# A change to a kernel

A Trainium2 kernel in Tile. Each change is traced through the code before it is run; then its result is given, and at the end why.

## The inputs

From the reference program:

~~~python
D_MODEL = 1024
BATCH = 1
SEQ = 512
DEPTH = 2
PLE_DIM = 256
HEAD_DIM = 64
SB_WIDTH = D_MODEL // 4
SB_HEADS = SB_WIDTH // HEAD_DIM
MLA_WIDTH = D_MODEL // 2
MLA_HEADS = MLA_WIDTH // HEAD_DIM
MLA_NOPE_DIM = 64
MLA_ROPE_DIM = 32
MLA_V_DIM = HEAD_DIM
MLA_Q_RANK = 384
MLA_KV_RANK = 256
CONV_WIDTH = D_MODEL // 4
CONV_K = 3
MIX_WIDTH = SB_WIDTH + MLA_WIDTH + CONV_WIDTH
IN_SIZES = (SB_WIDTH, SB_WIDTH, SB_WIDTH,
            MLA_Q_RANK, MLA_KV_RANK, MLA_ROPE_DIM,
            CONV_WIDTH, CONV_WIDTH, CONV_WIDTH)
IN_WIDTH = sum(IN_SIZES)
D_FF = 2816
Q_BLOCK = 128
ROPE_BASE = 10000.0
EPS = 1e-6
NEG_INF = -1e30
kernel_name = "hybrid_sb_mla_shortconv_macaron"
_drawn_inputs = setup_inputs
def setup_inputs(seed: int = 0) -> dict:
    key = jax.random.key(seed)
    ks = iter(jax.random.split(key, 32))
    def dense(shape, fan_in):
        return jax.random.normal(next(ks), shape, jnp.float32) * fan_in ** -0.5
    def gain(dim):
        return 1.0 + 0.05 * jax.random.normal(next(ks), (DEPTH, dim), jnp.float32)
    x = jax.random.normal(next(ks), (BATCH, SEQ, D_MODEL), jnp.float32)
    p = jax.random.normal(next(ks), (DEPTH, BATCH, SEQ, PLE_DIM), jnp.float32)
    offsets = jax.random.randint(next(ks), (BATCH, 1), 0, 1024, dtype=jnp.int32)
    positions = offsets + jnp.arange(SEQ, dtype=jnp.int32)[None, :]
    return {
        "x": x, "p": p, "positions": positions,
        "g_ffn1_pre": gain(D_MODEL),
        "w1_gate": dense((DEPTH, D_MODEL, D_FF), D_MODEL),
        "w1_up": dense((DEPTH, D_MODEL, D_FF), D_MODEL),
        "w1_down": dense((DEPTH, D_FF, D_MODEL), D_FF),
        "g_ffn1_post": gain(D_MODEL),
        "g_mix_pre": gain(D_MODEL),
        "w_in": dense((DEPTH, D_MODEL, IN_WIDTH), D_MODEL),
        "g_mla_q": gain(MLA_Q_RANK),
        "w_mla_uq": dense((DEPTH, MLA_Q_RANK, MLA_HEADS * (MLA_NOPE_DIM + MLA_ROPE_DIM)), MLA_Q_RANK),
        "g_mla_kv": gain(MLA_KV_RANK),
        "w_mla_ukv": dense((DEPTH, MLA_KV_RANK, MLA_HEADS * (MLA_NOPE_DIM + MLA_V_DIM)), MLA_KV_RANK),
        "w_conv": dense((DEPTH, CONV_K, CONV_WIDTH), CONV_K),
        "w_out": dense((DEPTH, MIX_WIDTH, D_MODEL), MIX_WIDTH),
        "g_mix_post": gain(D_MODEL),
        "g_ffn2_pre": gain(D_MODEL),
        "w2_gate": dense((DEPTH, D_MODEL, D_FF), D_MODEL),
        "w2_up": dense((DEPTH, D_MODEL, D_FF), D_MODEL),
        "w2_down": dense((DEPTH, D_FF, D_MODEL), D_FF),
        "g_ffn2_post": gain(D_MODEL),
        "g_ple_pre": gain(D_MODEL),
        "w_ple_gate": dense((DEPTH, D_MODEL, D_MODEL), D_MODEL),
        "w_ple_proj": dense((DEPTH, PLE_DIM, D_MODEL), PLE_DIM),
        "g_ple_post": gain(D_MODEL),
    }
def setup_inputs(seed=0):
    import zlib
    import numpy as np
    out = dict(_drawn_inputs(seed))
    spreads = {}
    factors = {'g_mla_q': 7.994, 'g_mla_kv': 5.278, 'g_ffn2_post': 2.95, 'g_ple_pre': 3.971}
    for name, (base, spread) in spreads.items():
        noise = np.random.default_rng([zlib.crc32(name.encode()), seed]).standard_normal(out[name].shape)
        drawn = base * np.exp(spread * noise) if base else spread * noise
        out[name] = __import__('jax').numpy.asarray(drawn.astype(out[name].dtype))
    for name, factor in factors.items():
        out[name] = (out[name] * factor).astype(out[name].dtype)
    return out
~~~

## The kernel

This version passes the check below. Lines that stand in the diff are not repeated here, as marked.

~~~python
import math
from contextlib import ExitStack
import numpy as np
import concourse.bass as bass
import concourse.tile as tile
from concourse import mybir
from concourse._compat import with_exitstack
F32 = mybir.dt.float32
F32R = mybir.dt.float32r
I32 = mybir.dt.int32
AF = mybir.ActivationFunctionType
ALU = mybir.AluOpType
PSUM = bass.MemoryType.PSUM
P = 128
S = 512
D = 1024
DEPTH = 2
NK = D // P
DFF = 2816
NF = DFF // P
TB = S // P
# ... lines 22 to 37 stand in the diff
    ("ffn1_pre", 8), ("ffn1_post", 8), ("mix_pre", 8), ("mix_post", 8),
    ("ffn2_pre", 8), ("ffn2_post", 8), ("ple_pre", 8), ("ple_post", 8),
    ("mla_q", 3), ("mla_kv", 2), ("conv", 6),
):
    G_COLS[_name] = _n
    _n += _w
G_N = _n
C_ID, C_MS, C_MM, C_TRI, C_ONE, C_COL = 0, 128, 256, 384, 512, 640
C_N = 644
_TWO_PI = 2 * math.pi
def _centered(v):
    return v - _TWO_PI * round(v / _TWO_PI)
def _constants():
    c = np.zeros((P, C_N), np.float32)
    i = np.arange(P)
    c[:, C_ID:C_ID + P] = np.eye(P)
    c[:, C_MS:C_MS + P] = np.where(i[:, None] >= i[None, :], NEG, 0.0)
    c[:, C_MM:C_MM + P] = np.where(i[None, :] > i[:, None], NEG, 0.0)
    c[:, C_TRI:C_TRI + P] = np.where(i[:, None] >= i[None, :], -1.0, 0.0)
    c[:, C_ONE:C_ONE + P] = -1.0
    c[:, C_COL] = (10000.0 ** (-(i % 16) / 16.0)).astype(np.float32)
    c[:, C_COL + 1] = np.where(i % 32 < 16, -1.0, 1.0)
    c[:, C_COL + 2] = math.pi / 2
    c[:, C_COL + 3] = 1.0
    return c
@with_exitstack
def hybrid_trunk(ctx: ExitStack, tc: tile.TileContext, a: dict, out: bass.AP):
    nc = tc.nc
    V, A, T, G = nc.vector, nc.scalar, nc.tensor, nc.gpsimd
    cst = ctx.enter_context(tc.tile_pool(name="cst", bufs=1))
    wp = ctx.enter_context(tc.tile_pool(name="wp", bufs=WBUFS))
    sp = ctx.enter_context(tc.tile_pool(name="sp", bufs=1))
    tp = ctx.enter_context(tc.tile_pool(name="tp", bufs=3))
    ps = ctx.enter_context(tc.tile_pool(name="ps", bufs=1, space=PSUM))
    def slot(dt=F32, name="s", tag="s"):
        return sp.tile([P, S], dt, tag=tag, name=name, bufs=SLOTS[tag])
    def aslot(dt=F32, name="a"):
        return slot(dt, name, "a")
    turn, dense = [0], [DENSE]
    def bank(name="ps", tag=None):
        if tag is None:
            tag = dense[0][turn[0] % len(dense[0])]
            turn[0] += 1
        return ps.tile([P, S], F32, tag=tag, name=name, bufs=BANKS[tag])
    def f(ap):
        return ap.bitcast(F32)
    def split(src, tag="s"):
        h, lo = slot(F32R, "h", tag), slot(F32R, "l", tag)
        A.copy(out=h, in_=src)
        V.tensor_tensor(out=lo, in0=src, in1=f(h), op=ALU.subtract)
        return h, lo
    x = [cst.tile([P, S], F32, name=f"x{k}") for k in range(NK)]
    for k in range(NK):
        nc.sync.dma_start(out=x[k], in_=a["x"][:, k, :])
    gains = cst.tile([P, DEPTH, G_N], F32, name="gains")
    nc.scalar.dma_start(out=gains, in_=a["small"])
    con = cst.tile([P, 4], F32, name="con")
    nc.scalar.dma_start(out=con, in_=a["const"][:, C_COL:C_COL + 4])
    ones_col = con[:, 3:4]
    ident = cst.tile([P, P], F32, name="ident")
    nc.scalar.dma_start(out=ident, in_=a["const"][:, C_ID:C_ID + P])
    tri = slot(name="tri")
    nc.scalar.dma_start(out=tri, in_=a["const"][:, C_MS:C_MS + 4 * P])
    conr = cst.tile([P, 5 * P], F32R, name="conr")
    A.copy(out=conr[:, 0:P], in_=ident)
    A.copy(out=conr[:, P:5 * P], in_=tri)
    ident_r = conr[:, C_ID:C_ID + P]
    masks_r = conr[:, C_MS:C_MS + P]
    maskm_r = conr[:, C_MM:C_MM + P]
    ntri_r = conr[:, C_TRI:C_TRI + P]
    nones_r = conr[:, C_ONE:C_ONE + P]
    half = cst.tile([P, DEPTH, 2, 8], F32, name="half")
    for l in range(DEPTH):
        for i, n in enumerate(("ffn1_post", "ffn2_post")):
            V.tensor_scalar(out=half[:, l, i, :], in0=gains[:, l, G_COLS[n]:G_COLS[n] + 8],
                            scalar1=0.5, scalar2=None, op0=ALU.mult)
# ... lines 114 to 162 stand in the diff
    class Squares:
        def __init__(self):
            self.acc, self.last, self.n = None, None, 0
        def add(self, src):
            sq = slot(name="sq")
            A.activation(out=sq, in_=src, func=AF.Square)
            if self.last is not None:
                if self.acc is None:
                    self.acc = self.last
                else:
                    G.tensor_tensor(out=self.acc, in0=self.acc, in1=self.last, op=ALU.add)
            self.last = sq
        def tiles(self):
            return [self.acc, self.last]
    def norm_in(l, name, update=None):
        hs, ls = [], []
        sq = Squares()
        if update is not None:
            update(0)
        for k in range(NK):
            g = gain(l, name, k)
            h, lo = slot(F32R, "xh"), slot(F32R, "xl")
            A.activation(out=h, in_=x[k], func=AF.Copy, scale=g)
            if update is not None and k + 1 < NK:
                update(k + 1)
            V.scalar_tensor_tensor(out=lo, in0=x[k], scalar=g, in1=f(h), op0=ALU.mult, op1=ALU.subtract)
            hs.append(h)
            ls.append(lo)
            sq.add(x[k])
        rt, rbp = rstd(sq.tiles(), D)
        rb = slot(name="rb")
        A.copy(out=rb, in_=rbp)
        return hs, ls, rt, rb
    def post(ys, sq, gcol, nxt):
        _, rbp = rstd(sq.tiles(), D)
        rb = slot(name="rbs")
        A.copy(out=rb, in_=rbp)
        def update(k):
            t = slot(name="t")
            if k % 2:
                G.tensor_tensor(out=t, in0=ys[k], in1=rb, op=ALU.mult)
            else:
                V.tensor_tensor(out=t, in0=ys[k], in1=rb if k else rbp, op=ALU.mult)
            V.scalar_tensor_tensor(out=x[k], in0=t, scalar=gcol(k), in1=x[k], op0=ALU.mult, op1=ALU.add)
            if nxt is None:
                nc.sync.dma_start(out=out[:, k, :], in_=x[k])
        if nxt is None:
            for k in range(NK):
                update(k)
            return None
        return norm_in(*nxt, update=update)
    def evac_y(m, o, sq):
        y = slot(name="y")
        sq.add(o)
        if m == NK - 1:
            A.copy(out=y, in_=o)
        else:
            V.tensor_copy(out=y, in_=o)
        return y
    def ffn(l, idx, state, nxt, before_post=None, early=None):
        xh, xl, rt, rb = state
        hid = []
        for m in range(NF):
            if m == 2 and early is not None:
# ... lines 227 to 250 stand in the diff
    def trig():
        posi = slot(I32, "posi")
        nc.scalar.dma_start(out=posi, in_=a["positions"].to_broadcast([P, S]))
        inv = con[:, 0:1]
        sign = con[:, 1:2]
        hpi = con[:, 2:3]
        M35, M23 = 1.5 * 2.0**35, 1.5 * 2.0**23
        c1 = round(_TWO_PI * 1024) / 1024
        c2 = _TWO_PI - c1
        t1, t0 = _centered(2.0**22), _centered(2.0**12)
        t1a, t0a = round(t1 * 1024) / 1024, round(t0 * 1024) / 1024
        def ts(o, i, s1, op0, s2=None, op1=ALU.bypass):
            V.tensor_scalar(out=o, in0=i, scalar1=s1, scalar2=s2, op0=op0, op1=op1)
        def fma(o, i, s, j):
            V.scalar_tensor_tensor(out=o, in0=i, scalar=s, in1=j, op0=ALU.mult, op1=ALU.add)
        ang, a1, a0, m1, m0, sm, n, r = (slot(name=q) for q in ("ang", "a1", "a0", "m1", "m0", "sm", "nn", "r"))
        V.tensor_copy(out=ang, in_=posi)
        ts(ang, ang, inv, ALU.mult)
        ts(a1, ang, M35, ALU.add, M35, ALU.subtract)
        V.tensor_tensor(out=a0, in0=ang, in1=a1, op=ALU.subtract)
        ts(m1, a1, 2.0**-22, ALU.mult, M23, ALU.add)
        ts(m1, m1, M23, ALU.subtract)
        ts(a1, a1, 2.0**-12, ALU.mult)
        fma(m0, m1, -1024.0, a1)
        ts(sm, m1, t1a, ALU.mult)
        fma(sm, m0, t0a, sm)
        V.tensor_tensor(out=n, in0=sm, in1=a0, op=ALU.add)
        ts(n, n, 1 / _TWO_PI, ALU.mult, M23, ALU.add)
        ts(n, n, M23, ALU.subtract)
        fma(r, n, -c1, sm)
        V.tensor_tensor(out=r, in0=r, in1=a0, op=ALU.add)
        fma(r, n, -c2, r)
        fma(r, m1, t1 - t1a, r)
        fma(r, m0, t0 - t0a, r)
        ts(n, r, 1 / _TWO_PI, ALU.mult, M23, ALU.add)
        ts(n, n, M23, ALU.subtract)
        fma(r, n, -c1, r)
        fma(r, n, -c2, r)
        lim = float(np.nextafter(np.float32(math.pi), np.float32(0)))
        ts(r, r, lim, ALU.min, -lim, ALU.max)
        A.activation(out=sin, in_=r, func=AF.Sin, scale=sign)
        V.scalar_tensor_tensor(out=r, in0=r, scalar=-1.0, in1=r, op0=ALU.mult, op1=ALU.max)
        A.activation(out=cos, in_=r, func=AF.Sin, scale=-1.0, bias=hpi)
    swap = [(i + 16) % 32 for i in range(32)]
    def sb_head(h, q, k, v, mix):
        pr, r0 = h // 2, 64 * (h % 2)
        rows = slice(r0, r0 + 64)
        qh, ql = q[pr]
        kh, kl = k[pr]
        vh, vl = v
        groups = (((1, 0), (3, 384)), ((2, 0),), ((0, 0),))
        widths = (512, 256, 512)
        where, zj = {}, {}
        sph, spl, wh, wl, z = [], [], [], [], []
        def scores(n):
            z.append(bank("z", "z"))
            for j, c0 in groups[n]:
                where[j] = (n, c0)
                zj[j] = z[n][:, c0:c0 + S - j * P]
                ks = slice(j * P, (j + 1) * P)
                qs = slice(j * P, S)
                T.matmul(zj[j][:, 0:P], ident_r, masks_r, start=c0 == 0, stop=False, skip_group_check=True)
                T.matmul(zj[j], kh[rows, ks], qh[rows, qs], start=False, stop=False, skip_group_check=True)
                T.matmul(zj[j], kh[rows, ks], ql[rows, qs], start=False, stop=False, skip_group_check=True)
                T.matmul(zj[j], kl[rows, ks], qh[rows, qs], start=False, stop=True, skip_group_check=True)
# ... lines 316 to 328 stand in the diff
            for j, _ in groups[n]:
                for j2 in range(j, TB):
                    b, c0 = where[j2]
                    w = S - j2 * P
                    lhs = ntri_r if j2 == j else nones_r
                    o = zj[j][:, (j2 - j) * P:]
                    for t in (sph, spl):
                        T.matmul(o, lhs, t[b][:, c0:c0 + w], start=False, stop=True, skip_group_check=True)
        def weights(n):
            w = widths[n]
            e, hh, ll = aslot(name="w"), aslot(F32R, "wh"), aslot(F32R, "wl")
            A.activation(out=e[:, :w], in_=z[n][:, :w], func=AF.Exp)
            A.copy(out=hh[:, :w], in_=e[:, :w])
            G.tensor_tensor(out=ll[:, :w], in0=e[:, :w], in1=f(hh[:, :w]), op=ALU.subtract)
            wh.append(hh)
            wl.append(ll)
        scores(0)
        scores(1)
        softplus(0)
        softplus(1)
        scores(2)
        after(0)
        after(1)
        softplus(2)
        weights(0)
        weights(1)
        after(2)
        weights(2)
        pv(wh, wl, where, vh, vl, pr, rows, mix)
    def pv(wh, wl, where, vh, vl, pr, rows, mix):
        o = bank("pv", "v")
        for j in range(TB):
            bnk, c0 = where[j]
            w = S - j * P
            vc = slice(pr * P, (pr + 1) * P)
            mm3(o[:, j * P:], vh[j][:, vc], vl[j][:, vc], wh[bnk][:, c0:c0 + w], wl[bnk][:, c0:c0 + w],
                j == 0, j == TB - 1)
        mh, ml = mix
        A.copy(out=mh[rows], in_=o[rows])
        V.tensor_tensor(out=ml[rows], in0=o[rows], in1=f(mh[rows]), op=ALU.subtract)
    MSCALE = 96.0**-0.5
    def mla_head(q, k, vh, vl, pr, rows, mix):
        qh, ql = q
        kh, kl = k
        groups = (((3, 0),), ((2, 0), (0, 384)), ((1, 0),))
        col = {3: 0, 2: 1, 0: 2, 1: 3}
# ... lines 375 to 380 stand in the diff
            cs = slice(c_0, c_0 + len(grp))
            for i, c0 in grp:
                w = (i + 1) * P
                o = s[:, c0:c0 + w]
                prob[i] = es[:, c0:c0 + w]
                t = slice(i * P, (i + 1) * P)
                T.matmul(o[:, w - P:], ident_r, maskm_r, start=c0 == 0, stop=False, skip_group_check=True)
                T.matmul(o, qh[0:96, t], kh[0:96, 0:w], start=False, stop=False, skip_group_check=True)
                T.matmul(o, qh[0:96, t], kl[0:96, 0:w], start=False, stop=False, skip_group_check=True)
                T.matmul(o, ql[0:96, t], kh[0:96, 0:w], start=False, stop=True, skip_group_check=True)
                V.tensor_reduce(out=mx[:, col[i]:col[i] + 1], in_=o, axis=mybir.AxisListType.X, op=ALU.max)
            V.tensor_scalar(out=mx[:, cs], in0=mx[:, cs], scalar1=-MSCALE, scalar2=None, op0=ALU.mult)
            for i, c0 in grp:
                c = col[i]
                A.activation(out=prob[i], in_=s[:, c0:c0 + (i + 1) * P], func=AF.Exp,
# ... lines 396 to 402 stand in the diff
        for n, grp in enumerate(tgroups):
            pt = bank("pt", "s")
            for j, c0 in grp:
# ... lines 406 to 412 stand in the diff
            V.tensor_tensor(out=ll[:, :w], in0=pt[:, :w], in1=f(hh[:, :w]), op=ALU.subtract)
            wh.append(hh)
            wl.append(ll)
        pv(wh, wl, where, vh, vl, pr, rows, mix)
    def mixer(l, state, nxt):
# ... lines 418 to 427 stand in the diff
            V.tensor_tensor(out=c, in0=o, in1=r, op=ALU.mult)
            return c
        def latent(ms, name):
            hs, sqs = [], []
            for j, m in enumerate(ms):
                c = scaled(in_tile(m), rb)
                g = gain(l, name, j)
                h, lo = slot(F32R, "ch"), slot(F32R, "cl")
                A.activation(out=h, in_=c, func=AF.Copy, scale=g)
                V.scalar_tensor_tensor(out=lo, in0=c, scalar=g, in1=f(h), op0=ALU.mult, op1=ALU.subtract)
                hs.append((h, lo))
                q = slot(name="sq")
                A.activation(out=q, in_=c, func=AF.Square)
# ... lines 441 to 465 stand in the diff
        vsh, vsl = ([slot(F32R, n).rearrange("p (b c) -> p b c", b=2) for _ in range(2)] for n in ("vsh", "vsl"))
        vh = [vsh[b // 2][:, b % 2] for b in range(TB)]
        vl = [vsl[b // 2][:, b % 2] for b in range(TB)]
        krt = tp.tile([P, TB, 32], F32, tag="krt", name="krt", bufs=1)
        for b in range(TB):
            o = vt[b]
            r = rt[:, b:b + 1]
            A.activation(out=vh[b], in_=o[:, 0:256], func=AF.Copy, scale=r)
# ... lines 474 to 496 stand in the diff
            u, y, b = slot(name="u"), slot(name="cy"), slot(name="cb")
            V.tensor_tensor(out=u, in0=in_tile(11 + j), in1=rb, op=ALU.mult)
            G.tensor_tensor(out=u, in0=u, in1=c, op=ALU.mult)
            V.tensor_scalar(out=y, in0=u, scalar1=gain(l, "conv", 3 * j + 2), scalar2=None, op0=ALU.mult)
            for i in (1, 0):
                n = 2 - i
                V.scalar_tensor_tensor(out=y[:, n:], in0=u[:, :S - n], scalar=gain(l, "conv", 3 * j + i),
                                       in1=y[:, n:], op0=ALU.mult, op1=ALU.add)
            V.tensor_tensor(out=b, in0=in_tile(13 + j), in1=rb, op=ALU.mult)
            G.tensor_tensor(out=y, in0=y, in1=b, op=ALU.mult)
# ... lines 507 to 513 stand in the diff
                ckv.extend(hs)
                norms["kt"], norms["k"] = latent_norm(sq, 256)
            else:
                hs, sq = latent((2, 3, 4), "mla_q")
                cq.extend(hs)
                _, norms["q"] = latent_norm(sq, 384)
        def values(_):
            wv = load_w(a["ukv_v"][l], 2, 512)
            for b in range(TB):
                o = bank("vm")
                vmh, vml = slot(F32R, "vmh"), slot(F32R, "vml")
# ... lines 525 to 533 stand in the diff
                vm.append((vmh, vml))
# ... lines 535 to 543 stand in the diff
            V.tensor_tensor(out=qs, in0=qs, in1=sin, op=ALU.mult)
            rope[g] = qr, qs
        heads = {}
        def project(pr):
# ... lines 548 to 595 stand in the diff
        for j in range(2):
            t = aslot(name="p")
            nc.sync.dma_start(out=t, in_=a["p"][l, :, j])
# ... lines 599 to 608 stand in the diff
        return proj
    def ple(l, state, proj, nxt):
# ... lines 611 to 620 stand in the diff
            V.tensor_tensor(out=y, in0=proj[m], in1=g1, op=ALU.mult)
            sq.add(y)
            ys.append(y)
        return post(ys, sq, lambda k: gain(l, "ple_post", k), nxt)
    cos = cst.tile([P, S], F32, name="cos")
    sin = cst.tile([P, S], F32, name="sin")
    state = norm_in(0, "ffn1_pre")
    for l in range(DEPTH):
        state, _ = ffn(l, 0, state, (l, "mix_pre"), early=None if l else trig)
        state = mixer(l, state, (l, "ffn2_pre"))
        state, proj = ffn(l, 1, state, (l, "ple_pre"), before_post=lambda: ple_proj(l))
        state = ple(l, state, proj, (l + 1, "ffn1_pre") if l + 1 < DEPTH else None)
def _tiles(w):
    l, kk, mm = w.shape
    return w.reshape(l, kk // P, P, mm // P, P).transpose(0, 3, 2, 1, 4)
def _layout(i):
    L = DEPTH
    a = {}
    a["x"] = i["x"][0].T.reshape(NK, P, S).transpose(1, 0, 2)
    a["p"] = i["p"][:, 0].transpose(0, 2, 1).reshape(L, 2, P, S).transpose(0, 2, 1, 3)
    a["positions"] = i["positions"]
    for n in (1, 2):
        a[f"w{n}_gu"] = np.stack([_tiles(i[f"w{n}_gate"]), _tiles(i[f"w{n}_up"])], axis=2)
        a[f"w{n}_down"] = _tiles(i[f"w{n}_down"])
    w = i["w_in"]
    a["win_f"] = _tiles(np.concatenate(
        [w[:, :, 1152:1408], w[:, :, 768:1152], w[:, :, 0:512], w[:, :, 1696:2208], w[:, :, 1440:1696]], axis=2))
# ... lines 648 to 661 stand in the diff
    a["const"] = _constants()
    return {k: np.ascontiguousarray(v) for k, v in a.items()}
def kernel(**inputs):
    import concourse.bacc as bacc
    from concourse.bass_utils import run_bass_kernel_spmd
    arrays = _layout({k: np.asarray(v) for k, v in inputs.items()})
    nc = bacc.Bacc("TRN2", target_bir_lowering=False, num_devices=1)
    aps = {
        k: nc.dram_tensor(f"in_{k}", v.shape, mybir.dt.from_np(v.dtype), kind="ExternalInput").ap()
        for k, v in arrays.items()
    }
    out = nc.dram_tensor("out", (P, NK, S), F32, kind="ExternalOutput").ap()
    with tile.TileContext(nc) as tc:
        hybrid_trunk(tc, aps, out)
    r = run_bass_kernel_spmd(nc, [{f"in_{k}": v for k, v in arrays.items()}], core_ids=[0])
    y = r.results[0]["out"]
    return np.ascontiguousarray(y.transpose(1, 0, 2).reshape(D, S).T)[None]
~~~

## The check

Each version is built for the chip and then run in the instruction-level simulator with its race detector on. The run must end, and the outputs must be finite and agree with the reference within bounds. A version can fail by a data race, a semaphore race, a deadlock, NaN or inf, wrong values, a read of memory that it has not written, or a refusal by the build. The simulator fills memory that was never written with NaN and refuses most reads of bytes that still belong to an earlier tile. Tile gives a tile its slot at its first write; tiles of one tag take their slots in the order in which the code first writes them, while other ready work may be reordered; a deadlock over slots is found when the kernel is built.

## Change 1, to the kernel above

~~~diff
--- before.py
+++ after.py
@@ -22,16 +22,16 @@
 EPS = 1e-6
 NEG = -(2.0**100)
 HEADS = 8
-WBUFS, RAWBUFS = 3, 2
-SLOTS = {"a": 24, "s": 51}
-WMAX = 1024
-HID_A = 9
-BANKS = {"z": 3, "s": 2, "v": 1, "d": 2}
-DENSE = "zsdzsdzv"
-DENSE_MIX = "sd"
-KEY_TILES = 3
-MIX_ORDER = "s0 s1 s2 s3 lk lq v0 r0 p0 m0 m1 c0 p1 m2 m3 c1 r1 p2 m4 m5 p3 m6 m7"
-DOWN_CHUNKS = ((0, 8), (8, 15), (15, 22))
+WBUFS, RAWBUFS = 6, 2
+SLOTS = {"a": 22, "m": 16, "s": 37}
+HID_TAGS = "m" * 8 + "a" * 8 + "s" * 6
+BANKS = {"z": 3, "s": 2, "v": 1, "d": 1, "f": 1}
+DENSE = "zsdzfsz"
+DENSE_MIX = "sdsf"
+KEY_TILES = 4
+MIX_ORDER = "s0 s1 s2 s3 c0 c1 lk lq k0 r0 p0 v0 p1 m0 f0 m1 f1 r1 p2 m2 f2 m3 f3 p3 m4 f4 m5 f5 m6 f6 m7 f7"
+DOWN_CHUNKS = ((0, 8), (8, 16), (16, 22))
+OUT_ORDER = (0, 1, 6, 7, 2, 3, 4, 5)
 G_COLS = {}
 _n = 0
 for _name, _w in (
@@ -114,49 +114,52 @@
     def gain(l, name, k):
         c = G_COLS[name] + k
         return gains[:, l, c:c + 1]
-    def load_w(src, *dims):
-        n = math.prod(dims)
-        assert n <= WMAX
-        raw = wp.tile([P, n], F32, tag="raw", name="raw", padded_shape=[P, WMAX], bufs=RAWBUFS)
+    def load_w(src, slabs, cols):
+        assert slabs * cols <= 2 * S
+        def tile_(dt, tag, n, width, **kw):
+            t = wp.tile([P, n * cols], dt, tag=tag, name=tag, padded_shape=[P, width], **kw)
+            return t.rearrange("p (a b) -> p a b", a=n)
+        raw = tile_(F32, "raw", slabs, 2 * S, bufs=RAWBUFS)
         nc.sync.dma_start(out=raw, in_=src)
-        h = wp.tile([P, n], F32R, tag="wh", name="wh", padded_shape=[P, WMAX])
-        lo = wp.tile([P, n], F32R, tag="wl", name="wl", padded_shape=[P, WMAX])
-        A.copy(out=h, in_=raw)
-        V.tensor_tensor(out=lo, in0=raw, in1=f(h), op=ALU.subtract)
-        if len(dims) == 2:
-            r = lambda t: t.rearrange("p (a b) -> p a b", a=dims[0])
-        else:
-            r = lambda t: t.rearrange("p (a b c) -> p a b c", a=dims[0], b=dims[1])
-        return r(h), r(lo)
+        per = S // cols
+        out = []
+        for k0 in range(0, slabs, per):
+            n = min(per, slabs - k0)
+            h, lo = tile_(F32R, "wh", n, S), tile_(F32R, "wl", n, S)
+            A.copy(out=h, in_=raw[:, k0:k0 + n])
+            V.tensor_tensor(out=lo, in0=raw[:, k0:k0 + n], in1=f(h), op=ALU.subtract)
+            out += [(h[:, k], lo[:, k]) for k in range(n)]
+        return out
     def mm3(o, wh, wl, xh, xl, start, stop):
         T.matmul(o, wh, xh, start=start, stop=False)
         T.matmul(o, wh, xl, start=False, stop=False)
         T.matmul(o, wl, xh, start=False, stop=stop)
     def rsqrt_cols(o, v4, inv_d):
-        c = 0.703952253
+        c0, c1 = 0.703952253, 2.38924456
+        a = 0.375 * c0**5
+        lam = a**-2
         t = lambda n, dt=F32: tp.tile([P, TB], dt, tag=n, name=n)
-        v, ti, y0, q, w, y1 = t("r_v"), t("r_t", I32), t("r_y0", I32), t("r_q"), t("r_w"), t("r_y1")
-        V.tensor_scalar(out=v, in0=v4, scalar1=inv_d, scalar2=EPS, op0=ALU.mult, op1=ALU.add)
-        V.tensor_scalar(out=ti, in0=v.bitcast(I32), scalar1=1, scalar2=None, op0=ALU.logical_shift_right)
-        V.tensor_scalar(out=y0, in0=ti, scalar1=-1.0, scalar2=float(0x5F1FFFF9), op0=ALU.mult, op1=ALU.add)
+        v, y0, q, z, w = t("r_v"), t("r_y0", I32), t("r_q"), t("r_z"), t("r_w")
+        V.tensor_scalar(out=v, in0=v4, scalar1=inv_d * lam, scalar2=EPS * lam, op0=ALU.mult, op1=ALU.add)
+        V.tensor_scalar(out=y0, in0=v.bitcast(I32), scalar1=-0.5, scalar2=float(0x5F1FFFF9 - 2**31),
+                        op0=ALU.mult, op1=ALU.add)
         y = f(y0)
-        V.tensor_tensor(out=q, in0=y, in1=y, op=ALU.mult)
-        V.tensor_tensor(out=q, in0=q, in1=v, op=ALU.mult)
-        V.scalar_tensor_tensor(out=y1, in0=q, scalar=2.38924456, in1=y, op0=ALU.subtract, op1=ALU.mult)
-        V.tensor_tensor(out=q, in0=y1, in1=y1, op=ALU.mult)
-        V.scalar_tensor_tensor(out=q, in0=q, scalar=c * c, in1=v, op0=ALU.mult, op1=ALU.mult)
-        V.tensor_scalar(out=w, in0=q, scalar1=-0.375 * c, scalar2=1.25 * c, op0=ALU.mult, op1=ALU.add)
-        V.tensor_tensor(out=w, in0=w, in1=q, op=ALU.mult)
-        V.scalar_tensor_tensor(out=o, in0=w, scalar=-1.875 * c, in1=y1, op0=ALU.add, op1=ALU.mult)
-    def rstd(sqs, dim):
-        st = bank("st", "d")[:, 0:TB]
+        V.tensor_tensor(out=q, in0=v, in1=y, op=ALU.mult)
+        V.tensor_tensor(out=q, in0=q, in1=y, op=ALU.mult)
+        V.scalar_tensor_tensor(out=z, in0=q, scalar=c1, in1=y, op0=ALU.subtract, op1=ALU.mult)
+        V.tensor_tensor(out=q, in0=v, in1=z, op=ALU.mult)
+        V.tensor_tensor(out=q, in0=q, in1=z, op=ALU.mult)
+        V.scalar_tensor_tensor(out=w, in0=q, scalar=-1.25 / (0.375 * c0**2), in1=q, op0=ALU.add, op1=ALU.mult)
+        V.scalar_tensor_tensor(out=o, in0=w, scalar=1.875 / (0.375 * c0**4), in1=z, op0=ALU.add, op1=ALU.mult)
+    def rstd(sqs, dim, tag="v"):
+        st = bank("st", tag)[:, 0:TB]
         for i, sq in enumerate(sqs):
             for b in range(TB):
                 T.matmul(st[:, b:b + 1], sq[:, b * P:(b + 1) * P], ones_col,
                          start=(i == 0 and b == 0), stop=(i == len(sqs) - 1), skip_group_check=True)
         rt = tp.tile([P, TB], F32, tag="rt", name="rt", bufs=4)
         rsqrt_cols(rt, st, 1.0 / dim)
-        rb = bank("rb", "d")
+        rb = bank("rb", tag)
         for b in range(TB):
             T.transpose(rb[:, b * P:(b + 1) * P], rt[:, b:b + 1].to_broadcast([P, P]), ident)
         return rt, rb
@@ -227,24 +230,24 @@
                 early()
             o = []
             for j in range(2):
-                wh, wl = load_w(a[f"w{idx + 1}_gu"][l, m, j], NK, P)
+                w = load_w(a[f"w{idx + 1}_gu"][l, m, j], NK, P)
                 b = bank()
                 for k in range(NK):
-                    mm3(b, wh[:, k], wl[:, k], xh[k], xl[k], k == 0, k == NK - 1)
+                    mm3(b, *w[k], xh[k], xl[k], k == 0, k == NK - 1)
                 o.append(b)
             g1, u1 = slot(name="g1"), slot(name="u1")
             V.tensor_tensor(out=g1, in0=o[0], in1=rb, op=ALU.mult)
             A.activation(out=g1, in_=g1, func=AF.Silu)
             V.tensor_tensor(out=u1, in0=o[1], in1=rb, op=ALU.mult)
             V.tensor_tensor(out=u1, in0=g1, in1=u1, op=ALU.mult)
-            hid.append(split(u1, "a" if m < HID_A else "s"))
+            hid.append(split(u1, HID_TAGS[m]))
         sq, ys = Squares(), []
         for m in range(NK):
             o = bank()
             for k0, k1 in DOWN_CHUNKS:
-                wh, wl = load_w(a[f"w{idx + 1}_down"][l, m, :, k0:k1, :], k1 - k0, P)
+                w = load_w(a[f"w{idx + 1}_down"][l, m, :, k0:k1, :], k1 - k0, P)
                 for k in range(k0, k1):
-                    mm3(o, wh[:, k - k0], wl[:, k - k0], *hid[k], k == 0, k == NF - 1)
+                    mm3(o, *w[k - k0], *hid[k], k == 0, k == NF - 1)
             ys.append(evac_y(m, o, sq))
         extra = before_post() if before_post else None
         return post(ys, sq, lambda k: half[:, l, idx, k:k + 1], nxt), extra
@@ -316,13 +319,14 @@
         def softplus(n):
             w = widths[n]
             e, s_, hh, ll = aslot(name="e"), aslot(name="s_"), aslot(F32R, "sph"), aslot(F32R, "spl")
-            A.activation(out=e[:, :w], in_=z[n][:, :w], func=AF.Abs)
+            V.tensor_scalar(out=e[:, :w].bitcast(I32), in0=z[n][:, :w].bitcast(I32), scalar1=0x7FFFFFFF,
+                            scalar2=None, op0=ALU.bitwise_and)
             A.activation(out=e[:, :w], in_=e[:, :w], func=AF.Exp, scale=-1.0)
             A.activation(out=e[:, :w], in_=e[:, :w], func=AF.Ln, bias=ones_col)
             V.scalar_tensor_tensor(out=s_[:, :w], in0=z[n][:, :w], scalar=0.0, in1=e[:, :w],
                                    op0=ALU.max, op1=ALU.add)
-            A.copy(out=hh[:, :w], in_=s_[:, :w])
-            G.tensor_tensor(out=ll[:, :w], in0=s_[:, :w], in1=f(hh[:, :w]), op=ALU.subtract)
+            V.tensor_copy(out=hh[:, :w], in_=s_[:, :w])
+            V.tensor_tensor(out=ll[:, :w], in0=s_[:, :w], in1=f(hh[:, :w]), op=ALU.subtract)
             sph.append(hh)
             spl.append(ll)
         def after(n):
@@ -375,6 +379,7 @@
         mx = tp.tile([P, TB], F32, tag="mx", name="mx")
         sm = tp.tile([P, TB], F32, tag="sm", name="sm")
         prob = {}
+        dg = aslot(name="dg").rearrange("p (b c) -> p b c", b=TB)
         for grp in groups:
             s, es = bank("s", "z"), aslot(name="es")
             c_0 = col[grp[0][0]]
@@ -396,7 +401,7 @@
                              bias=mx[:, c:c + 1], scale=MSCALE, accum_out=sm[:, c:c + 1])
             V.reciprocal(out=sm[:, cs], in_=sm[:, cs])
             for i, _ in grp:
-                V.tensor_scalar(out=prob[i], in0=prob[i], scalar1=sm[:, col[i]:col[i] + 1], scalar2=None,
+                V.tensor_scalar(out=dg[:, i], in0=ident, scalar1=sm[:, col[i]:col[i] + 1], scalar2=None,
                                 op0=ALU.mult)
         tgroups = (((2, 0),), ((3, 0), (1, 128)), ((0, 0),))
         where, wh, wl = {}, [], []
@@ -406,7 +411,7 @@
                 where[j] = (n, c0)
                 for i in range(j, TB):
                     o = c0 + (i - j) * P
-                    T.transpose(pt[:, o:o + P], prob[i][:, j * P:(j + 1) * P], ident)
+                    T.matmul(pt[:, o:o + P], prob[i][:, j * P:(j + 1) * P], dg[:, i], start=True, stop=True)
             w = c0 + S - j * P
             hh, ll = aslot(F32R, "pth"), aslot(F32R, "ptl")
             A.copy(out=hh[:, :w], in_=pt[:, :w])
@@ -418,10 +423,10 @@
         xh, xl, rt, rb = state
         dense[0] = DENSE_MIX
         def in_tile(m, tag=None):
-            wh, wl = load_w(a["win_f"][l, m], NK, P)
+            w = load_w(a["win_f"][l, m], NK, P)
             o = bank("in", tag)
             for k in range(NK):
-                mm3(o, wh[:, k], wl[:, k], xh[k], xl[k], k == 0, k == NK - 1)
+                mm3(o, *w[k], xh[k], xl[k], k == 0, k == NK - 1)
             return o
         def scaled(o, r, name="c"):
             c = slot(name=name)
@@ -441,25 +446,25 @@
                 sqs.append(q)
             return hs, sqs
         def latent_norm(sqs, dim):
-            r_t, r_p = rstd(sqs, dim)
+            r_t, r_p = rstd(sqs, dim, "d")
             r_b = slot(name="rb")
             A.copy(out=r_b, in_=r_p)
             return r_t, r_b
         q = []
         for m in (5, 6):
-            o = in_tile(m)
+            o = in_tile(m, "z")
             c = slot(name="c")
             V.scalar_tensor_tensor(out=c, in0=o, scalar=0.125, in1=rb, op0=ALU.mult, op1=ALU.mult)
-            q.append(split(c))
-        kk = [split(scaled(in_tile(m), rb)) for m in (7, 8)]
+            q.append(split(c, "m"))
+        kk = [split(scaled(in_tile(m, t), rb), "m") for m, t in ((7, "z"), (8, "v"))]
         vt = [bank("vt") for _ in range(TB)]
         for k0, k1 in ((0, 3), (3, 6), (6, 8)):
-            wh, wl = load_w(a["win_t"][l, :, k0:k1, :], k1 - k0, 288)
+            w = load_w(a["win_t"][l, :, k0:k1, :], k1 - k0, 288)
             for b in range(TB):
                 ob = vt[b][:, 0:288]
                 ts_ = slice(b * P, (b + 1) * P)
                 for k in range(k0, k1):
-                    wh_, wl_ = wh[:, k - k0], wl[:, k - k0]
+                    wh_, wl_ = w[k - k0]
                     T.matmul(ob, xh[k][:, ts_], wh_, start=(k == 0), stop=False)
                     T.matmul(ob, xh[k][:, ts_], wl_, start=False, stop=False)
                     T.matmul(ob, xl[k][:, ts_], wh_, start=False, stop=(k == NK - 1))
@@ -474,23 +479,10 @@
             V.scalar_tensor_tensor(out=vl[b], in0=o[:, 0:256], scalar=r, in1=f(vh[b]),
                                    op0=ALU.mult, op1=ALU.subtract)
             V.tensor_scalar(out=krt[:, b], in0=o[:, 256:288], scalar1=r, scalar2=None, op0=ALU.mult)
-        o = bank("krp")
-        for b in range(TB):
-            T.transpose(o[0:32, b * P:(b + 1) * P], krt[:, b], ident)
-        kr, krs = slot(name="kr"), slot(name="krs")
-        A.copy(out=kr[0:32], in_=o[0:32])
-        V.stream_shuffle(out=krs[0:32], in_=kr[0:32], mask=swap)
-        V.tensor_tensor(out=kr[0:32], in0=kr[0:32], in1=cos[0:32], op=ALU.mult)
-        V.tensor_tensor(out=krs[0:32], in0=krs[0:32], in1=sin[0:32], op=ALU.mult)
-        V.tensor_tensor(out=kr[0:32], in0=kr[0:32], in1=krs[0:32], op=ALU.add)
-        keys = [(aslot(F32R, "kh"), aslot(F32R, "kl")) for _ in range(KEY_TILES)]
-        for kh, kl in keys:
-            A.copy(out=kh[64:96], in_=kr[0:32])
-            V.tensor_tensor(out=kl[64:96], in0=kr[0:32], in1=f(kh[64:96]), op=ALU.subtract)
         halves = {}
         def mix(k):
             if k not in halves:
-                halves[k] = slot(F32R, "mh"), slot(F32R, "ml")
+                halves[k] = slot(F32R, "mh", "m"), slot(F32R, "ml", "m")
             return halves[k]
         def conv(j):
             c = scaled(in_tile(9 + j), rb)
@@ -507,7 +499,21 @@
             mh, ml = mix(6 + j)
             A.copy(out=mh, in_=y)
             G.tensor_tensor(out=ml, in0=y, in1=f(mh), op=ALU.subtract)
-        ckv, cq, vm, norms = [], [], [], {}
+        ckv, cq, vm, keys, norms = [], [], [], [], {}
+        def rotary_key(_):
+            o = bank("krp")
+            for b in range(TB):
+                T.transpose(o[0:32, b * P:(b + 1) * P], krt[:, b], ident)
+            kr, krs = slot(name="kr"), slot(name="krs")
+            A.copy(out=kr[0:32], in_=o[0:32])
+            V.stream_shuffle(out=krs[0:32], in_=kr[0:32], mask=swap)
+            V.tensor_tensor(out=kr[0:32], in0=kr[0:32], in1=cos[0:32], op=ALU.mult)
+            V.tensor_tensor(out=krs[0:32], in0=krs[0:32], in1=sin[0:32], op=ALU.mult)
+            V.tensor_tensor(out=kr[0:32], in0=kr[0:32], in1=krs[0:32], op=ALU.add)
+            keys[:] = [(aslot(F32R, "kh"), aslot(F32R, "kl")) for _ in range(KEY_TILES)]
+            for kh, kl in keys:
+                A.copy(out=kh[64:96], in_=kr[0:32])
+                V.tensor_tensor(out=kl[64:96], in0=kr[0:32], in1=f(kh[64:96]), op=ALU.subtract)
         def latents(n):
             if n == "k":
                 hs, sq = latent((0, 1), "mla_kv")
@@ -525,9 +531,9 @@
                 ts_ = slice(b * P, (b + 1) * P)
                 for k in range(2):
                     h, lo = ckv[k]
-                    T.matmul(o, h[:, ts_], wv[0][:, k], start=(k == 0), stop=False)
-                    T.matmul(o, h[:, ts_], wv[1][:, k], start=False, stop=False)
-                    T.matmul(o, lo[:, ts_], wv[0][:, k], start=False, stop=(k == 1))
+                    T.matmul(o, h[:, ts_], wv[k][0], start=(k == 0), stop=False)
+                    T.matmul(o, h[:, ts_], wv[k][1], start=False, stop=False)
+                    T.matmul(o, lo[:, ts_], wv[k][0], start=False, stop=(k == 1))
                 r = norms["kt"][:, b:b + 1]
                 A.activation(out=vmh, in_=o, func=AF.Copy, scale=r)
                 V.scalar_tensor_tensor(out=vml, in0=o, scalar=r, in1=f(vmh), op0=ALU.mult, op1=ALU.subtract)
@@ -535,9 +541,9 @@
         rope = {}
         def rotary(g):
             uqw = load_w(a["uq_r"][l, :, g], 3, P)
-            o = bank("qr")
+            o = bank("qr", "d")
             for k in range(3):
-                mm3(o, uqw[0][:, k], uqw[1][:, k], *cq[k], k == 0, k == 2)
+                mm3(o, *uqw[k], *cq[k], k == 0, k == 2)
             qr, qs = scaled(o, norms["q"], "qr"), slot(name="qs")
             V.stream_shuffle(out=qs, in_=qr, mask=swap)
             V.tensor_tensor(out=qr, in0=qr, in1=cos, op=ALU.mult)
@@ -548,48 +554,59 @@
             g, p2 = int(pr) // 2, int(pr) % 2
             rq_b, rkv_b = norms["q"], norms["k"]
             qr, qs = rope[g]
-            uqn = load_w(a["uq_n"][l, :, pr], 3, P)
-            qo = bank("qo")
+            w = load_w(a["pair"][l, pr], 5, P)
+            qo = bank("qo", "d")
             for k in range(3):
-                mm3(qo, uqn[0][:, k], uqn[1][:, k], *cq[k], k == 0, k == 2)
-            uk = load_w(a["ukv_k"][l, :, pr], 2, P)
-            ko = bank("ko")
+                mm3(qo, *w[k], *cq[k], k == 0, k == 2)
+            ko = bank("ko", "d")
             for k in range(2):
-                mm3(ko, uk[0][:, k], uk[1][:, k], *ckv[k], k == 0, k == 1)
+                mm3(ko, *w[3 + k], *ckv[k], k == 0, k == 1)
             for j in range(2):
                 rows = slice(64 * j, 64 * j + 64)
                 i = 2 * p2 + j
                 r32 = slice(32 * i, 32 * i + 32)
-                qf, kf = aslot(name="qf"), aslot(name="kf")
+                qf, kf = slot(name="qf"), slot(name="kf")
                 V.tensor_tensor(out=qf[0:64], in0=qo[rows], in1=rq_b[rows], op=ALU.mult)
                 G.tensor_tensor(out=qf[64:96], in0=qr[r32], in1=qs[r32], op=ALU.add)
                 V.tensor_tensor(out=kf[0:64], in0=ko[rows], in1=rkv_b[rows], op=ALU.mult)
-                qh, ql = aslot(F32R, "qh"), aslot(F32R, "ql")
+                qh, ql = slot(F32R, "qh"), slot(F32R, "ql")
                 A.copy(out=qh[0:96], in_=qf[0:96])
-                V.tensor_tensor(out=ql[0:96], in0=qf[0:96], in1=f(qh[0:96]), op=ALU.subtract)
+                G.tensor_tensor(out=ql[0:96], in0=qf[0:96], in1=f(qh[0:96]), op=ALU.subtract)
                 kh, kl = keys[(2 * pr + j) % KEY_TILES]
                 A.copy(out=kh[0:64], in_=kf[0:64])
-                V.tensor_tensor(out=kl[0:64], in0=kf[0:64], in1=f(kh[0:64]), op=ALU.subtract)
+                G.tensor_tensor(out=kl[0:64], in0=kf[0:64], in1=f(kh[0:64]), op=ALU.subtract)
                 heads[2 * pr + j] = (qh, ql), (kh, kl)
         def mla(h):
             pr, j = h // 2, h % 2
             mla_head(*heads[h], *zip(*vm), pr, slice(64 * j, 64 * j + 64), mix(2 + pr))
         def sb(h):
             sb_head(h, q, kk, (vh, vl), mix(h // 2))
+        part = {}
+        def out_first(m):
+            if m % 2 == 0:
+                part["w"] = load_w(a["wo_a"][l, m // 2], 8, P)
+            o = bank("wo", "f")
+            for k in range(4):
+                mm3(o, *part["w"][m % 2 * 4 + k], *mix(OUT_ORDER[k]), k == 0, k == 3)
+            part[m] = slot(name="part")
+            A.copy(out=part[m], in_=o)
         table = tc.keep_in_program_order(A.preload_act_table_set("natural_log_exp_and_others"))
         with tc.issue_after(table.ins):
             for step in MIX_ORDER.split():
-                fn = dict(s=sb, m=mla, p=project, r=rotary, c=conv, l=latents, v=values)[step[0]]
+                fn = dict(s=sb, m=mla, f=out_first, p=project, r=rotary, c=conv, l=latents, v=values, k=rotary_key)[step[0]]
                 fn(int(step[1]) if step[1].isdigit() else step[1])
         sq, ys = Squares(), []
         dense[0] = DENSE
         for m in range(NK):
+            if m % 2 == 0:
+                w = load_w(a["wo_b"][l, m // 2], 8, P)
             o = bank("wo")
-            wh, wl = load_w(a["w_out"][l, m], NK, P)
-            order = (0, 1, 6, 7, 2, 3, 4, 5)
-            for k in order:
-                mm3(o, wh[:, k], wl[:, k], *mix(k), k == order[0], k == order[-1])
-            ys.append(evac_y(m, o, sq))
+            for k in range(4, 8):
+                mm3(o, *w[m % 2 * 4 + k - 4], *mix(OUT_ORDER[k]), k == 4, k == 7)
+            y = slot(name="y")
+            V.tensor_tensor(out=y, in0=o, in1=part[m], op=ALU.add)
+            sq.add(y)
+            ys.append(y)
         return post(ys, sq, lambda k: gain(l, "mix_post", k), nxt)
     def ple_proj(l):
         pin, proj = [], []
@@ -599,10 +616,10 @@
             pin.append(split(t, "a"))
         for m in range(NK):
             if m % 4 == 0:
-                pw = load_w(a["ple_proj"][l, :, m:m + 4], 4, 2, P)
+                pw = load_w(a["ple_proj"][l, m // 4], 8, P)
             o = bank()
             for k in range(2):
-                mm3(o, pw[0][:, m % 4, k], pw[1][:, m % 4, k], *pin[k], k == 0, k == 1)
+                mm3(o, *pw[m % 4 * 2 + k], *pin[k], k == 0, k == 1)
             t = aslot(name="pp")
             A.copy(out=t, in_=o)
             proj.append(t)
@@ -611,10 +628,10 @@
         xh, xl, rt, rb = state
         sq, ys = Squares(), []
         for m in range(NK):
-            wh, wl = load_w(a["ple_gate"][l, m], NK, P)
+            w = load_w(a["ple_gate"][l, m], NK, P)
             og = bank()
             for k in range(NK):
-                mm3(og, wh[:, k], wl[:, k], xh[k], xl[k], k == 0, k == NK - 1)
+                mm3(og, *w[k], xh[k], xl[k], k == 0, k == NK - 1)
             g1, y = slot(name="g1"), slot(name="y")
             V.tensor_tensor(out=g1, in0=og, in1=rb, op=ALU.mult)
             A.activation(out=g1, in_=g1, func=AF.Sigmoid)
@@ -648,14 +665,17 @@
     t = np.concatenate([w[:, :, 512:768], w[:, :, 1408:1440]], axis=2)
     a["win_t"] = t.reshape(L, NK, P, 288).transpose(0, 2, 1, 3)
     uq = i["w_mla_uq"].reshape(L, 3, P, HEADS, 96)
-    a["uq_n"] = uq[..., :64].reshape(L, 3, P, 4, P).transpose(0, 2, 3, 1, 4)
+    uq_n = uq[..., :64].reshape(L, 3, P, 4, P).transpose(0, 3, 2, 1, 4)
     a["uq_r"] = uq[..., 64:].reshape(L, 3, P, 2, P).transpose(0, 2, 3, 1, 4)
     ukv = i["w_mla_ukv"].reshape(L, 2, P, HEADS, P)
-    a["ukv_k"] = ukv[..., :64].reshape(L, 2, P, 4, P).transpose(0, 2, 3, 1, 4)
+    ukv_k = ukv[..., :64].reshape(L, 2, P, 4, P).transpose(0, 3, 2, 1, 4)
+    a["pair"] = np.concatenate([uq_n, ukv_k], axis=3)
     a["ukv_v"] = ukv[..., 64:].reshape(L, 2, P, 512).transpose(0, 2, 1, 3)
-    a["w_out"] = _tiles(i["w_out"])
+    wo = _tiles(i["w_out"]).reshape(L, 4, 2, P, NK, P).transpose(0, 1, 3, 2, 4, 5)
+    for n, ks in (("wo_a", OUT_ORDER[:4]), ("wo_b", OUT_ORDER[4:])):
+        a[n] = wo[:, :, :, :, list(ks)].reshape(L, 4, P, 8, P)
     a["ple_gate"] = _tiles(i["w_ple_gate"])
-    a["ple_proj"] = _tiles(i["w_ple_proj"]).transpose(0, 2, 1, 3, 4)
+    a["ple_proj"] = _tiles(i["w_ple_proj"]).reshape(L, 2, 4, P, 2, P).transpose(0, 1, 3, 2, 4, 5).reshape(L, 2, P, 8, P)
     cols = [i["g_" + n].reshape(L, -1, P).transpose(2, 0, 1) for n in list(G_COLS)[:-1]]
     cv = i["w_conv"].reshape(L, 3, 2, P).transpose(3, 0, 2, 1).reshape(P, L, 6)
     a["small"] = np.concatenate(cols + [cv], axis=2)
~~~

### Trace

1. The hunks in order.
- Constants: WBUFS 6; SLOTS a 22, m 16, s 37; HID_TAGS; PSUM tags z3 s2 v1 d1 f1; DENSE, DENSE_MIX; KEY_TILES 4; new MIX_ORDER, DOWN_CHUNKS, OUT_ORDER.
- load_w: one raw tile of 1024 columns; wh and wl tiles of 512 columns; returns a list of pairs.
- rsqrt_cols: rescaled, shift removed, new seed constant. rstd: bank tag "v" by default.
- ffn: new indexing; hid tags.
- softplus: Abs becomes a bitwise_and on V; hh and ll move to V.
- mla_head: new tile dg; the transpose becomes a matmul against dg.
- mixer: tags of in_tile, q, kk; latent_norm on "d"; the rotary key block moves into rotary_key; mix on "m".
- values, rotary, project: indexing, banks "d", qf/kf/qh/ql on "s", ql and kl on G.
- out_first on bank "f", part tiles; second half of w_out plus an add.
- ple_proj, ple, _layout: pair, wo_a, wo_b, ple_proj.

2. Space. Slots: 24+51 = 75 before, 22+16+37 = 75 after. wp: 2×4 KiB + 2×3×4 KiB = 32 KiB before, 2×4 + 2×6×2 = 32 KiB after. PSUM: 3+2+1+1+1 = 8 banks. No growth.

3. load_w. (8,128): per = 4, two pairs. (3,288): 864 ≤ 1024, per = 1, three pairs, all read across the b loop, within 6 bufs. (2,512): two pairs. (5,128): 4+1. (6,128): 4+2. In out_first, `part["w"]` lives from f0 to f1 with no load_w between them (`f0 m1 f1`); the same holds for f2/f3, f4/f5, f6/f7.

4. Does rsqrt_cols give the right value and sign? The seed is `-0.5*bits(v) + (0x5F1FFFF9 - 2**31)`. For bits 0x3F800000 this is 0x3F5FFFF9 − 2^31, about −1.08e9, inside int32. In two's complement that is 0xBF5FFFF9, so y = −y0 with y0 the former seed; fp32 rounding moves it by about 2^7 bit units, which a seed absorbs. Then q = v·y0², z = (q−c1)(−y0) = (c1−q)y0 > 0, and c0·z = y1 ≈ v^-1/2. With q = v·z² = t/c0², t = v·y1²: o = (q² − 1.25q/(0.375c0²) + 1.875/(0.375c0⁴))·y1/c0 = (0.375t² − 1.25t + 1.875)·y1/(0.375c0⁵) = v^-1/2 / a. As v = lam·v_true and lam^-1/2 = a, o = v_true^-1/2. The scale cancels.

5. softplus. `bitwise_and` with 0x7FFFFFFF on I32 views clears the sign; output is SBUF, one input is PSUM. The Trainium skill, "DVE: scalar operands, raw-bit mode, write accounting and state across instructions", states that AND is exact on the lane and an immediate is taken as raw bits. How the builder encodes the integer is not printed. `V.tensor_copy(out=hh...)` writes F32R, as `lo` already is written by V in split.

6. dg matmul. out[key, q'] = Σ_q prob[q,key]·dg[q,q'] = prob[q',key]/sum[q'], the normalised transpose. All four dg[:, i] are written in the group loop (i = 3; 2, 0; 1) before the tgroups loop reads them. Each matmul has `start=True, stop=True` on its own columns; by the Trainium skill, "PSUM — Partial Sum Buffer", a first matmul clears written-bits, not data, so earlier blocks stay readable. Both operands are F32.

7. PSUM rotation. DENSE "zsdzfsz" has 7 bank() calls per cycle; per ffn 44+8, ple_proj 8, ple 8, mixer tail 8. Consecutive o[0], o[1] share a tag only at z→z (3 slots). The four vt banks are live together: any four consecutive letters of "sdsf" are s, s, d, f, matching 2+1+1. In rstd with one slot, `st` is read by the first op of rsqrt_cols only, so `rb` follows it. In post, rbp is read by `A.copy(out=rb...)` and update(0), neither of which needs the next rstd. In project, `qo` and `ko` both take "d" with one slot: can ko's write wait on something that needs ko? qo is released after `qf[0:64]` for j = 0 and j = 1. The j = 0 `kf` op needs ko and stands between them in program order; it is ready work that may be reordered. The constraint is the first-write order of tag "s": qf0, kf0, qh0, ql0, qf1.

8. Following that order. Tiles of one tag are first written in the order in which the code writes them. qf1 is `slot(name="qf")`, tag "s", first written by `V.tensor_tensor(out=qf[0:64], in0=qo[rows], ...)` in trip j = 1. kf0 is also tag "s", first written in trip j = 0 by `V.tensor_tensor(out=kf[0:64], in0=ko[rows], ...)`. So:
- qf1's write comes after kf0's write.
- kf0's write reads ko, so it comes after `mm3(ko, ...)`.
- ko is `bank("ko", "d")` with `BANKS["d"] = 1`, so its first write needs qo's release.
- qo's release needs every reader, including qf1's write.
The four waits close a cycle, first at p0. Before the change `bank("qo")` and `bank("ko")` took consecutive letters of "sd", different tags, and d had 2 slots, so both were live together. The printed lines give a slot deadlock, found at build.

9. Tag "m". ffn: hid 0..7 take 16, released after the down matmuls. Mixer: q and kk take 8; mix(0), mix(1) take 4; mix(6), mix(7) take 4; total 16. mix(2) at m0 needs q/kk freed, which s3 does. mix(2..5) reuse those 8. It fits exactly.

10. Tag "a". sb_head peak: sph/spl 6, plus e, s_, weights 9, transient; below 22. mla: keys 8, dg 1, es 3, pth/ptl 6 = 18. ffn: hid 8..15 take 16; ple_proj's t, pin and proj follow the down matmuls. Closed by the count.

11. Keys. `keys[(2*pr+j) % 4]`: p0 fills 0,1; p1 fills 2,3; p2 overwrites 0,1 after m0, m1 and before m4; p3 overwrites 2,3 after m2, m3. k0 precedes p0 and writes rows 64:96. `rope[1]` comes from r1 before p2.

12. Output split. f0 reads mix 0, 1, 6, 7, all written by s0..s3, c0, c1. wo has axes (L, pair, P, j, k, P); selecting four k and reshaping gives slab j·4+idx, matching `m % 2 * 4 + k`. pair stacks uq 0..2 then ukv 3..4. ple_proj slab is (m%4)·2+k. `y = o + part[m]` has one PSUM input.

13. Tag "s" at 37: xh/xl/rb 17, vsh/vsl 4, ckv 4, cq 6 and norms 2 give 33 during lq before temporaries; vsh/vsl free after s3, leaving 29 plus up to 3 sq and c. Tight but fits; a miss here would also be a deadlock.

14. Weighing. Values, layouts and space close. The qo/ko pair on the single "d" bank, with kf0 ordered before qf1 in tag "s", forms a cycle independent of the schedule, and it is met at build before any simulation. An operand refusal at the bitwise_and is possible but not shown by any line. The forecast is a deadlock.

Verdict before the run: it deadlocks (chance of passing: 6 in 100).

### Result

The version deadlocked.

~~~text
DeadlockException: Deadlock detected!
Tile s_4509 (needed by I-4511, InstMatmult from kernel.py::392) is waiting for a slot of tag 'z' of pool 'ps' (bufs=3); all of that tag's slots are held by s_4401, s_4412, s_4430.
Tile wh_4483 (needed by I-4485, InstTensorCopy from kernel.py::129) is waiting for a slot of tag 'wh' (without tag= or offset=, a tile's tag is its name) of pool 'wp' (bufs=6); all of that tag's slots are held by wh_4246, wh_4250, wh_4295, wh_4299, wh_4349, wh_4353.
Tile raw_4626 (needed by I-4627, InstDMACopy from kernel.py::123) is waiting for a slot of tag 'raw' (without tag= or offset=, a tile's tag is its name) of pool 'wp' (bufs=2); all of that tag's slots are held by raw_4481, raw_4604.
Tile ko_4264 (needed by I-4265, InstMatmult from kernel.py::134) is waiting for a slot of tag 'd' of pool 'ps' (bufs=1); all of that tag's slots are held by qo_4254.
If the tiles on a line above must be live at the same time, raise bufs= for their tag or give some of them another tag.
  line 694, in kernel: with tile.TileContext(nc) as tc:
~~~

## Trying a fix

Step 8 found this cycle. `ko_4264` waits for tag `d` (bufs=1), held by `qo_4254`, both of the first `project`. The lines for `z`, `wh` and `raw` are later work stalled behind it. The repair gives `ko` the bank `f`, idle during `project`.

~~~diff
--- before.py
+++ after.py
@@ -559,5 +559,5 @@
             for k in range(3):
                 mm3(qo, *w[k], *cq[k], k == 0, k == 2)
-            ko = bank("ko", "d")
+            ko = bank("ko", "f")
             for k in range(2):
                 mm3(ko, *w[3 + k], *ckv[k], k == 0, k == 1)
~~~

With `qo` on `d` and `ko` on `f`, both stay live until their j = 1 readers. Every earlier user of `f` is read before `project` in code order, and `out_first` follows it, so no new cycle arises. PSUM stays at 8 banks. Tag `s` peaks near 36 of 37 in `p2`, likely the tightest count. The integer mask in `softplus` and the rescaled root are still unproved in a run. Chance of passing: 83 in 100.

The patched version passed the check.

The run confirms that `ko` on `f` cures the cycle and that the tag counts hold; the `softplus` mask and the rescaled root pass with it, neither tested alone, and the patched version was not run on a chip. "`out_first` follows it" is false for `p2` and `p3`: `f0` and `f1` come before `p2`. It gives up `ko` on `d`; `ko` now takes turns with `out_first`. Tag `v`, which `project` does not use either, might be another place; it was not tried.

## Why change 1 failed

The deciding rule is the check's: tiles of one tag are first written in code order. In tag "s", `kf` of j = 0 precedes `qf` of j = 1, so a read of `ko` had to come before the last read of `qo`, whose slot `ko` needed. In the earlier kernel, `bank("qo")` and `bank("ko")` took consecutive letters of "sd" and so different tags.

On a chip. The build stops while the instructions are being ordered, so no program exists and nothing reaches a chip.

The trace in hindsight. Steps 7 and 8 decided it. Step 7 has one false phrase: the j = 0 `kf` op "is ready work that may be reordered". It needs `ko` and is a first write in tag "s"; step 8 corrected this.

Step 5 left the encoding of 0x7FFFFFFF to unprinted builder code. Step 13 counted tag "s" only during lq, not after `vm`, `qh`, `ql` and `part` join it. The patched version keeps both, so the build accepts the `bitwise_and` and 37 slots suffice. "First at p0" fits the holders listed, though the message does not name the step.

To carry over. When two tiles are moved onto a tag with one slot, check that every reader of the first can run without the second. A reader of the second that comes earlier in the first-write order of a shared tag closes a cycle.
